# A change to a kernel

A Trainium2 kernel in raw Bass. Each change is traced through the code before it is run; then its result is given, and at the end why.

## The inputs

From the reference program:

~~~python
D_MODEL = 1024
BATCH = 1
SEQ = 256
DEPTH = 2
HEAD_DIM = 64
N_HEADS_SB = 8
N_HEADS_MOBA = 8
W_SB = N_HEADS_SB * HEAD_DIM
W_MOBA = N_HEADS_MOBA * HEAD_DIM
N_BRANCH = 2
IN_COLS = 3 * W_SB + 3 * W_MOBA + N_BRANCH * D_MODEL
SB_Q_BLOCK = 128
MOBA_BLOCK = 256
MOBA_TOPK = 3
MOBA_Q_CHUNK = 16
REL_BUCKETS = 32
REL_MAX_DIST = 128
D_FF = 3584
N_EXPERTS = 8
TOP_K = 2
D_FF_EXPERT = 3584
N_DENSE = (DEPTH + 1) // 2
N_MOE = DEPTH // 2
N_MOD = 6
EPS = 1e-6
NEG_INF = -1e30
kernel_name = 'hybrid_stickbreak_moba_moe_block'
_drawn_inputs = setup_inputs
def setup_inputs(seed: int = 0) -> dict:
    key = jax.random.key(seed)
    ks = jax.random.split(key, 20)
    f32 = jnp.float32
    def w(k, shape, fan_in, mult=1.0):
        return jax.random.normal(k, shape, f32) * (mult * fan_in ** -0.5)
    def gain(k, shape):
        return 1.0 + 0.05 * jax.random.normal(k, shape, f32)
    return {
        'x': jax.random.normal(ks[0], (BATCH, SEQ, D_MODEL), f32),
        'c': jax.random.normal(ks[1], (BATCH, D_MODEL), f32),
        'w_mod': w(ks[2], (DEPTH, D_MODEL, N_MOD * D_MODEL), D_MODEL, 0.5),
        'b_mod': 0.01 * jax.random.normal(ks[3], (DEPTH, N_MOD * D_MODEL), f32),
        'g_mix_pre': gain(ks[4], (DEPTH, D_MODEL)),
        'g_mix_post': gain(ks[5], (DEPTH, D_MODEL)),
        'g_ffn_pre': gain(ks[6], (DEPTH, D_MODEL)),
        'g_ffn_post': gain(ks[7], (DEPTH, D_MODEL)),
        'w_in': w(ks[8], (DEPTH, D_MODEL, IN_COLS), D_MODEL),
        'w_proj_sb': w(ks[9], (DEPTH, W_SB, D_MODEL), W_SB),
        'w_proj_moba': w(ks[10], (DEPTH, W_MOBA, D_MODEL), W_MOBA),
        'w_out': w(ks[11], (DEPTH, D_MODEL, D_MODEL), D_MODEL),
        'rel_bias': 0.5 * jax.random.normal(ks[12], (REL_BUCKETS, N_HEADS_MOBA), f32),
        'w1_dense': w(ks[13], (N_DENSE, D_MODEL, D_FF), D_MODEL),
        'w3_dense': w(ks[14], (N_DENSE, D_MODEL, D_FF), D_MODEL),
        'w2_dense': w(ks[15], (N_DENSE, D_FF, D_MODEL), D_FF),
        'w_router': w(ks[16], (N_MOE, D_MODEL, N_EXPERTS), D_MODEL),
        'w1_moe': w(ks[17], (N_MOE, N_EXPERTS, D_MODEL, D_FF_EXPERT), D_MODEL),
        'w3_moe': w(ks[18], (N_MOE, N_EXPERTS, D_MODEL, D_FF_EXPERT), D_MODEL),
        'w2_moe': w(ks[19], (N_MOE, N_EXPERTS, D_FF_EXPERT, D_MODEL), D_FF_EXPERT),
    }
def setup_inputs(seed=0):
    import zlib
    import numpy as np
    out = dict(_drawn_inputs(seed))
    spreads = {}
    factors = {}
    for name, (base, spread) in spreads.items():
        noise = np.random.default_rng([zlib.crc32(name.encode()), seed]).standard_normal(out[name].shape)
        drawn = base * np.exp(spread * noise) if base else spread * noise
        out[name] = __import__('jax').numpy.asarray(drawn.astype(out[name].dtype))
    for name, factor in factors.items():
        out[name] = (out[name] * factor).astype(out[name].dtype)
    return out
~~~

## The kernel

This version passes the check below. Parts that the changes do not touch are left out, as marked.

~~~python
from contextlib import ExitStack
import concourse.bass as bass
from concourse import mybir
F32 = mybir.dt.float32
F32R = mybir.dt.float32r
I32 = mybir.dt.int32
ALU = mybir.AluOpType
ACT = mybir.ActivationFunctionType
AX = mybir.AxisListType.X
P = 128
D = 1024
KC = D // P
S = 256
C = S // P
DH = 64
HEADS = 8
DEPTH = 2
NB = 512
UNIT = 2048
FF = 3584
FBLK = FF // NB
E = 8
# ... lines 23 to 27 left out
FFN_UNITS = 6 * FBLK
# ... lines 29 to 32 left out
FIRST = 8
# ... lines 34 to 41 left out
FFN_BASE = [0, 2 * FBLK]
# ... lines 43 to 46 left out
def _ring():
# ... lines 48 to 57 left out
    assert next(mods, None) is None
# ... lines 59 to 66 left out
def build(nc, x_d, c_d, mod_units, b_mod, g_rows, pre_units,
          rel_bias, w_router, moe_units, onehot_d, dist_scratch, xn_rows, y_rows, out_d):
    with ExitStack() as ctx:
# ... lines 70 to 90 left out
        qk = sb("qk", [P, 4 * 4 * S])
# ... lines 92 to 94 left out
        hid = qk[:, 0:C * NB].rearrange("p (c n) -> p c n", c=C)
        silu = qk[:, C * NB:2 * C * NB].rearrange("p (c n) -> p c n", c=C)
        rows = qk[:, 2048:3072]
# ... lines 98 to 111 left out
        ident = sb("ident", [P, P])
# ... lines 113 to 159 left out
        bank = [ps[:, i, :] for i in range(8)]
# ... lines 161 to 249 left out
        g_done = sem("g_done")
        gT_done = sem("gT_done")
        gh_done = sem("gh_done")
        gl_done = sem("gl_done")
# ... lines 254 to 267 left out
        gath_done = sem("gath_done")
        tokid_set = sem("tokid_set")
        rows_out = sem("rows_out")
        rows_in = sem("rows_in")
# ... lines 272 to 308 left out
        def wait_at_least(eng, semaphore, value):
            if not isinstance(value, int) or value > 0:
                eng.wait_ge(semaphore, value)
        def split_hi(act, s, r=0, halves=(0, 1)):
# ... lines 313 to 315 left out
            for h in halves:
                part = slice(h * D, (h + 1) * D)
                nc.scalar.activation(whi[:, home(s), part], raw[:, slot(s), part], ACT.Copy).then_inc(hi_done, 1)
        def split_lo(dve, s, r=0, halves=(0, 1)):
            if 0 in halves:
                wait_at_least(dve, unit_used, freed(s, r))
            for h in halves:
                part = slice(h * D, (h + 1) * D)
                dve.wait_ge(hi_done, splits(s, r) * 2 + (h + 1))
                nc.vector.tensor_tensor(wlo[:, home(s), part], raw[:, slot(s), part],
                                        whi[:, home(s), part].bitcast(F32), ALU.subtract).then_inc(lo_done, 1)
# ... lines 327 to 349 left out
        T_BANK = [None, (6, 4), (6, 4), (6, 0)]
# ... lines 351 to 362 left out
        def _(sp):
# ... lines 364 to 369 left out
            for pos, (kind, n) in enumerate(RING):
                if pos >= RAW:
# ... lines 372 to 374 left out
                    elif was == "unit":
# ... lines 376 to 393 left out
            def load_block(item, e, b):
                for j in range(6):
                    load(BLOCK0 + 6 + j, item * FBLK + b, moe_units[e * FFN_UNITS + b * 6 + (4 + j)])
# ... lines 397 to 400 left out
            def load_later_blocks(item, e, p=None):
                for b in range(2):
                    load_block(item, e, b)
                if p is not None:
                    store_rows(p)
                with sp.Fori(2, FBLK - 1) as b:
                    load_block(item, e, b)
            def load_down(item, prev, first):
                for j in range(2):
                    load(BLOCK0 + first + j, item * FBLK, moe_units[prev * FFN_UNITS + (FFN_UNITS - 2 + j)])
            def load_item(item, e, prev, p):
                for j in range(4):
                    load(BLOCK0 + j, item * FBLK, moe_units[e * FFN_UNITS + j])
                load_down(item, prev, 4)
                load_later_blocks(item, e, p)
# ... lines 416 to 424 left out
            last = sp.value_load(ctli[0:1, bass.ds(more + 2, 1)], min_val=0, max_val=E - 1)
            load_down(more + 1, last, 0)
# ... lines 427 to 434 left out
        def _(act):
            def first_norm():
# ... lines 437 to 448 left out
                def quarter(n, done):
                    part = slice(n * NB, (n + 1) * NB)
                    nc.scalar.activation(whi[:, home(0), part], raw[:, slot(0), part], ACT.Copy).then_inc(done, 1)
# ... lines 452 to 470 left out
            def square_y(q, i):
                c, half = divmod(i, 2)
                cols = slice(half * NB, (half + 1) * NB)
                if q == 1:
                    act.wait_ge(yadd_done, 4 * (FBLK - 1) + i + 1)
# ... lines 476 to 553 left out
            def mixer(l):
                base = MIX1 if l else MIX0
                def block_out(i):
# ... lines 557 to 563 left out
                    if l:
                        first = 2 * ((i + 1) % 2)
                    else:
                        first = 2 * i if i < 4 else 2 * (i % 2)
                    src = ps[:, first:first + 2, :]
# ... lines 569 to 572 left out
                    elif j in (2, 5):
# ... lines 574 to 629 left out
                for u in range(MIX_UNITS - 2):
# ... lines 631 to 640 left out
                    elif u < 20 and u % 2 == 1 and (l or u > 8):
# ... lines 642 to 656 left out
            def ffn_silu(n, t, units):
                for c in range(n):
                    act.wait_ge(unit_used, units)
                    wait_at_least(act, g_done, t * n + base_of[n])
                    nc.scalar.activation(silu[:, c, :], bank[c][:], ACT.Silu).then_inc(silu_done, 1)
            def ffn_ghi(n, t, c, out):
                act.wait_ge(gT_done, t * n + (base_of[n] + c + 1))
                nc.scalar.activation(out, bank[6 + c][:].rearrange("p (k t) -> p k t", k=4),
                                     ACT.Copy).then_inc(gh_done, 1)
            base_of = {2: FFN_BASE[0], 1: FFN_BASE[1]}
# ... lines 667 to 698 left out
            for t in range(1, FBLK):
# ... lines 700 to 722 left out
            def tokens(item, half):
                act.wait_ge(gath_done, item * 2 + (half + 1))
# ... lines 725 to 728 left out
            def expert_hi(item, half):
                ks = slice(4 * half, 4 * half + 4)
                act.wait_ge(h32e_done, item * KC + (4 * half + 4 - KC))
# ... lines 732 to 742 left out
            def item(n, p=None):
                if p is None:
# ... lines 745 to 751 left out
                r = n * FBLK
                for b in range(1 if p is None else 0, FBLK):
                    s0 = BLOCK0 + 6 * b
                    for j in range(6):
                        if b == FBLK - 1 and j == 4:
# ... lines 757 to 759 left out
                        if p is None and (b, j) == (1, 2):
                            ffn_ghi(1, 0, 0, expert_hidden(0)[0])
                        if j == 5:
                            ffn_ghi(1, n * FBLK + b, 0, expert_hidden(b)[0])
                        split_hi(act, s0 + j + LEAD, r)
                        if j == 1:
                            ffn_silu(1, n * FBLK + b, number(s0, r) + 2)
                        if (b, j) == (1, 0) and p is not None:
# ... lines 768 to 774 left out
            item(0)
            act.wait_ge(ctl_done, 1)
            more = act.value_load(ctli[0:1, 1:2], min_val=E - 1, max_val=ITEMS - 1)
            with act.Fori(0, more) as p:
                item(p + 1, p)
# ... lines 780 to 787 left out
        def _(dve):
# ... lines 789 to 796 left out
            def first_norm():
# ... lines 798 to 807 left out
                for k in range(KC):
# ... lines 809 to 815 left out
                    def quarter(n, ready, done):
                        part = slice(n * NB, (n + 1) * NB)
                        dve.wait_ge(ready, 1)
                        nc.vector.tensor_tensor(wlo[:, home(0), part], raw[:, slot(0), part],
                                                whi[:, home(0), part].bitcast(F32), ALU.subtract).then_inc(done, 1)
# ... lines 821 to 865 left out
            def gated_y(q, i):
# ... lines 867 to 869 left out
                if q == 1:
                    dve.wait_ge(yadd_done, 4 * (FBLK - 1) + i + 1)
# ... lines 872 to 903 left out
            def last_add(i):
# ... lines 905 to 907 left out
                dve.wait_ge(yadd_done, 4 * (FBLK - 1) + i)
# ... lines 909 to 1067 left out
            def ffn_g(n, t, units):
                for c in range(n):
                    dve.wait_ge(unit_used, units)
                    dve.wait_ge(silu_done, t * n + (base_of[n] + c + 1))
                    wait_at_least(dve, gT_done, t * n + base_of[n])
                    nc.vector.tensor_tensor(hid[:, c, :], silu[:, c, :], bank[(2 if n == 2 else 1) + c][:], ALU.mult)\
                        .then_inc(g_done, 1)
            def ffn_glo(n, t, c, hi, lo):
                dve.wait_ge(gh_done, t * n + (base_of[n] + c + 1))
                nc.vector.tensor_tensor(lo, bank[6 + c][:].rearrange("p (k t) -> p k t", k=4), hi.bitcast(F32),
                                        ALU.subtract).then_inc(gl_done, 1)
# ... lines 1079 to 1091 left out
            base_of = {2: FFN_BASE[0], 1: FFN_BASE[1]}
# ... lines 1093 to 1098 left out
            for whole, part in ((lower, lowerR), (nones[:], nonesR), (upper, upperR), (ones[:], onesR)):
                nc.vector.tensor_copy(part[:], whole).then_inc(onepass, 1)
# ... lines 1101 to 1109 left out
            for c in range(C):
# ... lines 1111 to 1115 left out
                nc.vector.tensor_tensor(hid[:, c, :], silu[:, c, :], bank[2 + c][:], ALU.mult).then_inc(g_done, 1)
# ... lines 1117 to 1119 left out
            for t in range(FBLK - 1):
                s0 = FFN0 + 4 + 6 * t
                for j in range(6):
# ... lines 1123 to 1125 left out
                    if j == 5 and t < FBLK - 2:
# ... lines 1127 to 1133 left out
                if t < FBLK - 2:
# ... lines 1135 to 1178 left out
            def expert_slots(item):
                nc.vector.tensor_copy(cur[:, 0, :], posI[:, :, bass.ds(item, 1)].rearrange("p c o -> p (c o)"))\
                    .then_inc(cur_done, 1)
                dve.wait_ge(cur_done, item + 1)
                slots_of(cur[:, 0, :])
            def expert_lo(item, half):
                ks = slice(4 * half, 4 * half + 4)
                dve.wait_ge(ehi_done, item * 2 + (half + 1))
                nc.vector.tensor_tensor(hlo[:, ks, 0:P], h32e[:, ks, :], hhi[:, ks, 0:P].bitcast(F32), ALU.subtract)\
                    .then_inc(elo_done, 1)
            def first_tokens(half):
                dve.wait_ge(gath_done, half + 1)
# ... lines 1191 to 1252 left out
            def item(n, p=None):
                if p is None:
# ... lines 1255 to 1259 left out
                r = n * FBLK
                for b in range(1 if p is None else 0, FBLK):
                    s0 = BLOCK0 + 6 * b
                    for j in range(6):
                        if b == FBLK - 1 and j == 4:
# ... lines 1265 to 1267 left out
                        if p is None and (b, j) == (1, 2):
                            ffn_glo(1, 0, 0, *expert_hidden(0))
                        if j == 5:
                            ffn_glo(1, n * FBLK + b, 0, *expert_hidden(b))
                        split_lo(dve, s0 + j + LEAD, r)
                        if j == 3:
                            ffn_g(1, n * FBLK + b, number(s0, r) + 4)
                        if p is None and b >= 3 and j < 4:
                            token_rows(4 * (b - 3) + j)
                        if (b, j) == (2, 1):
                            if p is None:
                                dve.wait_ge(gath_done, 2)
# ... lines 1280 to 1283 left out
            item(0)
            dve.wait_ge(ctl_done, 1)
            more = dve.value_load(ctli[0:1, 1:2], min_val=E - 1, max_val=ITEMS - 1)
            with dve.Fori(0, more) as p:
                item(p + 1, p)
# ... lines 1289 to 1329 left out
        def _(pool):
# ... lines 1331 to 1344 left out
            for tile, value in ((ident[:], 0.0), (upper, 1.0), (lower, -1.0)):
# ... lines 1346 to 1353 left out
            select(ident[:], ALU.not_equal, -1, 1, 0, 1.0).then_inc(const, 1)
# ... lines 1355 to 1442 left out
            def fetch(n):
                pool.wait_ge(idx_sb, n + 1)
                pool.wait_ge(gath_done, n * 2 + 2)
                wait_at_least(pool, spare_set, n)
                nc.gpsimd.tensor_tensor(spare[:], tokid[:, 0:1], tokid[:, 1:2], ALU.add).then_inc(spare_set, 1)
                nc.gpsimd.indirect_dma_start(rows, None, xn_rows, bass.IndirectOffsetOnAxis(ap=idx[:, 0:1], axis=0))\
                    .then_inc(rows_in, 16)
# ... lines 1450 to 1473 left out
            def add_rows(c, quarter, s=None):
                if s is not None:
                    pool.wait_ge(unit_used, number(s, more * FBLK) + 1)
# ... lines 1477 to 1479 left out
            last = BLOCK0 + 6 * (FBLK - 2)
# ... lines 1481 to 1487 left out
            add_rows(0, 3, last)
            for quarter in range(4):
                add_rows(1, quarter, last + 2 + 2 * quarter)
            last_norm()
        @block.tensor
        def _(pe):
            def three(out, a_hi, a_lo, b_hi, b_lo, first, last, check=True):
                kw = {} if check else {"skip_group_check": True}
                nc.tensor.matmul(out, a_hi, b_hi, start=first, stop=False, **kw)
                nc.tensor.matmul(out, a_lo, b_hi, start=False, stop=False, **kw)
                return nc.tensor.matmul(out, a_hi, b_lo, start=False, stop=last, **kw)
# ... lines 1499 to 1506 left out
            def transposes(n, c):
                if n < 3:
                    pe.wait_ge(xn_done, C * n + c + 1)
                elif c == 0:
                    pe.wait_ge(x_done, C * 2 + 1)
                rows_of = x if n == 3 else xn
                first = T_BANK[n][c] if n else c
                for half in range(2):
# ... lines 1515 to 1519 left out
                    for k in range(4):
                        kk = 4 * half + k
                        ins = nc.tensor.transpose(bank[first + (half if n else 2 * half)][:, k * P:(k + 1) * P],
                                                  rows_of[:, c, kk * P:(kk + 1) * P], ident[:])
                    ins.then_inc(xT_done, 1)
            def rows_half(s, a_hi, a_lo, kcs, out, first, last, c, between=None):
                w_hi, w_lo = unit(s, NB)
                cs = slice(c * P, (c + 1) * P)
                for k in range(4):
                    if c == 0 and k == 2:
                        rest(s)
                    if k == 2 and between is not None:
                        between()
                    ins = three(out, a_hi[:, kcs + k, cs], a_lo[:, kcs + k, cs], w_hi[:, k, :], w_lo[:, k, :],
                                first and k == 0, last and k == 3)
# ... lines 1535 to 1544 left out
            def phase_start(n, banks, added=0):
                s0 = NEXT[n]
                for c in range(C):
                    for j in range(4):
                        if j == 0:
                            ins = whole_half(n, c, bank[banks[0] + c])
                        else:
# ... lines 1552 to 1557 left out
                            def between():
                                transposes(n, 1)
                            ins = rows_half(s0 + j, hhi, hlo, 4 * (j % 2), bank[banks[j] + c], j == 2, j % 2 == 1, c,
                                            between if (c, j) == (0, 3) else None)
                        if c:
                            ins.then_inc(unit_used, 1)
                        elif n == 1 and j % 2:
                            ins.then_inc(first_up, 1)
            def gate_half(q, out, half):
                pe.wait_ge(gd_done, q + 1)
                for k in range(4):
                    column = gcol[:, 4 * half + k:4 * half + k + 1].broadcast_to([P, P])
                    ins = nc.tensor.transpose(out[:, k * P:(k + 1) * P], column, ident[:])
# ... lines 1571 to 1574 left out
            def mixer(l):
                base = MIX1 if l else MIX0
                def rows_step(s, a_hi, a_lo, kcs, banks, first, last, between=None):
                    w_hi, w_lo = unit(s, NB)
                    for c in range(C):
                        cs = slice(c * P, (c + 1) * P)
                        for k in range(4):
                            if c == 0 and k == 2:
                                rest(s)
                            ins = three(bank[banks[c]][:], a_hi[:, kcs + k, cs], a_lo[:, kcs + k, cs], w_hi[:, k, :],
                                        w_lo[:, k, :], first and k == 0, last and k == 3)
                        if c == 0 and between is not None:
                            between()
                    return ins
                def columns_step(s, kh, b2, between):
                    w_hi, w_lo = unit(s, NB)
                    for cc in range(4):
                        out = bank[b2 + cc // 2][:, (cc % 2) * S:(cc % 2 + 1) * S]
                        cols = slice(cc * P, (cc + 1) * P)
                        for k in range(4):
                            if cc == 0 and k == 2:
                                rest(s)
                            kk = 4 * kh + k
                            ins = three(out, w_hi[:, k, cols], w_lo[:, k, cols], hhi[:, kk, :], hlo[:, kk, :],
                                        kh == 0 and k == 0 and cc % 2 == 0, kh == 1 and k == 3, check=False)
                        if cc == 1:
                            between()
# ... lines 1602 to 1631 left out
                def scores(p):
                    if p == 0:
                        pe.wait_ge(onepass, 2)
                    for s in range(2):
                        z = bank[4 + 2 * (p % 2) + s]
                        rows = slice(s * DH, (s + 1) * DH)
                        b = 0 if p < 4 else 2
                        qT = qkT[rows, b, p % 4, :]
                        kT = qkT[rows, b + 1, p % 4, :]
# ... lines 1641 to 1649 left out
                def arguments(p):
                    for s in range(2):
                        z = bank[4 + 2 * (p % 2) + s]
                        if p < 4:
                            pe.wait_ge(lm_split, 8 * l + 2 * p + s + 1)
                            for part in (lm_hi[:, s, :], lm_lo[:, s, :]):
                                nc.tensor.matmul(z[:, 0:384], lowerR[:], part, start=False, stop=True,
                                                 skip_group_check=True)
                            for part in (lm_hi[:, s, S:384], lm_lo[:, s, S:384]):
                                ins = nc.tensor.matmul(z[:, P:S], nonesR[:], part, start=False, stop=True,
                                                       skip_group_check=True)
                            ins.then_inc(arg_done, 1)
                        else:
                            pe.wait_ge(mo_p, 2 * (8 * l + 2 * (p - 4) + s + 1))
                            nc.tensor.transpose(z[:, 0:P], eb[:, s, S:384], ident[:])
                            nc.tensor.transpose(z[:, P:S], eb[:, s, 0:P], ident[:])
                            nc.tensor.transpose(z[:, S:384], eb[:, s, P:S], ident[:]).then_inc(arg_done, 1)
                def weighted(p):
# ... lines 1668 to 1672 left out
                    for s in range(2):
                        rows = slice(s * DH, (s + 1) * DH)
                        cols = slice((2 * (p % 4) + s) * DH, (2 * (p % 4) + s + 1) * DH)
                        nc.tensor.matmul(out[rows, 0:S], vals[:, p // 4, 0, cols], at_p[:, s, 0:S], start=True, stop=True)
                        ins = nc.tensor.matmul(out[rows, P:S], vals[:, p // 4, 1, cols], at_p[:, s, S:384], start=False,
# ... lines 1678 to 1687 left out
                    if a < 8:
                        pe.wait_ge(blk_evac, BLK * l + NEED[l][a])
                        wait_at_least(pe, olo_done, 8 * l + a - 1 if a >= 2 else 0)
                        scores(a)
                for u in range(4 if l else 0, MIX_UNITS - 3):
                    s = base + u
                    def between():
                        attention(2 * u)
                    if u or l:
                        use(s)
                    if u < FIRST and l == 0:
                        pe.wait_ge(hlo_done, u + 1)
                        first_blocks(u).then_inc(unit_used, 1)
                    elif u < 20:
                        i, kh = divmod(u, 2)
                        j = ORDER[l][i]
                        if l:
                            b2 = 2 * ((i + 1) % 2)
                            if kh == 0:
                                pe.wait_ge(blk_evac, BLK * l + i - 1)
                        else:
                            b2 = 2 * (i % 2)
                            if kh == 0:
                                pe.wait_ge(blk_evac, i - 3 if i < 6 else i - 1)
                        if j in (0, 1, 3, 4):
                            ins = columns_step(s, kh, b2, between)
                        else:
                            ins = rows_step(s, hhi, hlo, 4 * kh, (b2, b2 + 1), kh == 0, kh == 1, between)
                        ins.then_inc(unit_used, 1)
                    elif u < 24:
                        half, branch = divmod(u - 20, 2)
                        if u == 20:
                            pe.wait_ge(blk_evac, BLK * l + 9)
                            pe.wait_ge(olo_done, 8 * l + 4)
                        if u == 21:
                            pe.wait_ge(blk_evac, BLK * (l + 1))
                            pe.wait_ge(olo_done, 8 * l + 8)
                            if l:
                                pe.wait_ge(wsum_done, 1)
                                nc.tensor.matmul(bank[7][:, 0:E], ones[:], wsum[:], start=True, stop=True)\
                                    .then_inc(off_ps, 1)
                        if u == 23:
                            pe.wait_ge(mg_evac, 8 * l + (4 if l else 2))
                        b0 = MERGE_BANK[l][u - 20]
                        rows_step(s, ohi, olo, 4 * branch, (b0, b0 + 1), True, True, between).then_inc(unit_used, 1)
                    else:
                        pe.wait_ge(mlo_done, 4 * l + 2)
                        pe.wait_ge(mg_evac, 8 * l + 4)
                        rows_step(s, hhi, hlo, 0, (2, 3), True, False).then_inc(unit_used, 1)
                    attention(2 * u + 1)
                    if u in (22, 24):
                        half = (u - 22) // 2
                        if l and u == 22:
                            pe.wait_ge(off_sb, 1)
                        for c in range(C):
                            pe.wait_ge(mg_evac, 8 * l + 4 * half + 3 + c)
                            if half:
                                pe.wait_ge(mlo_done, 4 * l + c + 1)
                            for k in range(4):
                                kk = 4 * half + k
                                ins = nc.tensor.transpose(bank[6 + c][:, k * P:(k + 1) * P],
                                                          merged[:, c, kk * P:(kk + 1) * P], ident[:])
                            ins.then_inc(mT_done, 1)
                    if u == 24:
                        gate_rows(2 * l)
                for c in range(C):
                    for u in range(MIX_UNITS - 3, MIX_UNITS):
                        s = base + u
                        kh, half = divmod(u - 24, 2)
                        if c == 0:
                            use(s)
                        if u == 25 and c == 0:
                            pe.wait_ge(mg_evac, 8 * l + 6)
                        if u == 26:
                            pe.wait_ge(mlo_done, 4 * l + 3 + c)
                        def between():
                            transposes(2 * l + 1, 0)
                        ins = rows_half(s, hhi, hlo, 4 * kh, bank[(4 if half else 2) + c], kh == 0, kh == 1, c,
                                        between if (c, u) == (1, MIX_UNITS - 1) else None)
                        if c:
# ... lines 1768 to 1774 stand in the diff
                    cs = slice(c * P, (c + 1) * P)
                    for k in range(4):
                        if c == 0 and k == 2:
# ... lines 1778 to 1784 stand in the diff
                for k in range(4):
                    ins = nc.tensor.transpose(bank[6 + c][:, k * P:(k + 1) * P], hid[:, c, k * P:(k + 1) * P], ident[:])
                ins.then_inc(gT_done, 1)
            def dense_down(t, s, r, b):
                pe.wait_ge(gl_done, t * 2 + 2)
                pe.wait_ge(silu_done, t * 2 + 4)
                pe.wait_ge(yadd_done, t * 4 + 4)
                for part in range(2):
                    use(s + part, r)
                    w_hi, w_lo = unit(s + part, D)
                    for c in (1, 0) if part else (0, 1):
                        for half in range(2):
                            cols = slice(half * NB, (half + 1) * NB)
                            for k in range(2):
                                if k and half == 0:
                                    rest(s + part, r)
                                hk = hidden_half(b).start + 2 * part + k
                                cs = slice(c * P, (c + 1) * P)
                                ins = three(bank[(0 if c else 4) + half][:], ohi[:, hk, cs], olo[:, hk, cs],
                                            w_hi[:, k, cols], w_lo[:, k, cols], part == 0 and k == 0,
                                            part == 1 and k == 1)
                            if part and not (c == 0 and half):
                                ins.then_inc(yp_done, 1)
                            if not part and (c, half) in ((0, 1), (1, 1)):
                                if c:
                                    ins.then_inc(unit_used, 1)
                                hidden_T(2, t + 1, c)
                    if part:
                        ins.then_inc(unit_used, 1)
            def dense_end():
                t = FBLK - 2
                s0 = MIX1 - 4
                def piece(s, c, part, b, half, first, last):
                    w_hi, w_lo = unit(s, D)
                    for k in range(2):
                        if c == 0 and half == 0 and k == 1:
                            rest(s)
                        hk = hidden_half(b).start + 2 * part + k
                        cs = slice(c * P, (c + 1) * P)
                        ins = three(bank[Y_BANK[1][2 * c + half]], ohi[:, hk, cs], olo[:, hk, cs],
                                    w_hi[:, k, half * NB:(half + 1) * NB], w_lo[:, k, half * NB:(half + 1) * NB],
                                    first and k == 0, last and k == 1)
                    return ins
                pe.wait_ge(gl_done, t * 2 + 2)
                pe.wait_ge(silu_done, t * 2 + 4)
                pe.wait_ge(yadd_done, t * 4 + 4)
                use(s0)
                for c in range(C):
                    for half in range(2):
                        ins = piece(s0, c, 0, t, half, True, False)
                    if c:
                        ins.then_inc(unit_used, 1)
                    hidden_T(2, t + 1, c)
                for c in range(C):
                    for n in range(1, 4):
                        if c == 0:
                            use(s0 + n)
                        if n == 2:
                            pe.wait_ge(gl_done, t * 2 + 3 + c)
                        for half in range(2):
                            ins = piece(s0 + n, c, n % 2, t + n // 2, half, False, n == 3)
                            if n == 3 and not (c and half):
                                ins.then_inc(yh_done, 1)
                            if n == 3 and c and half == 0:
# ... lines 1849 to 1855 stand in the diff
                for k in range(2):
                    if k:
                        rest(s, r)
                    kk = 2 * part + k
                    for half in range(2):
# ... lines 1861 to 1866 stand in the diff
            pe.wait_ge(cond_in, 16)
            for half in range(2):
                nc.tensor.matmul(bank[6 + half], ones[0:1, :], gate[0:1, half * NB:(half + 1) * NB], start=True,
                                 stop=True).then_inc(cond_ps, 1)
            pe.wait_ge(rel_in, 32)
            nc.tensor.matmul(bank[5][0:HEADS, 0:DIST], relx, onehot, start=True, stop=True).then_inc(dist_ps, 1)
            pe.wait_ge(const, 8)
            pe.wait_ge(small_in, 16 * 2)
            nc.tensor.transpose(bank[4][:, 0:DEPTH * MODS], rowsM, ident[0:DEPTH * MODS, 0:DEPTH * MODS])\
                .then_inc(cols_ps, 1)
            nc.tensor.transpose(bank[4][:, P:P + 64], rowsB, ident[0:64, 0:64]).then_inc(cols_ps, 1)
            for c in range(C):
                transposes(0, c)
            mixer(0)
            phase_start(1, (0, 0, 2, 2))
            for c in range(C):
                hidden_T(2, 0, c)
            for t in range(FBLK - 1):
                s0 = FFN0 + 4 + 6 * t
                for j in range(6):
                    if j == 0:
                        pe.wait_ge(silu_done, t * 2 + 2)
                        pe.wait_ge(yadd_done, t * 4 + 2)
                    if j == 2:
                        pe.wait_ge(g_done, t * 2 + 2)
                    if j < 4:
                        up(2, s0 + j, 0, j % 2, 2 * (j // 2))
                    if j == 4 and t < FBLK - 2:
                        if t == 3:
                            pe.wait_ge(gate_sb, 4)
                        dense_down(t, s0 + 4, 0, t)
                    if t == 3 and j in (0, 2):
                        if j:
                            pe.wait_ge(gate_sb, 3)
                        gate_half(1, bank[7], j // 2)
            dense_end()
            phase_start(2, (2, 2, 0, 0), 4 * FBLK)
            mixer(1)
            pe.wait_ge(gate_sb, 6)
            def keep_busy(count):
                for i in range(count):
                    nc.tensor.matmul(bank[2][:, 0:P], ones[:], nones[:], start=True, stop=True)
            for c in range(C):
                if c:
                    gate_rows(3)
                    transposes(3, c)
                for k in range(KC):
                    pe.wait_ge(h32b if k >= 4 else h32a, KC * 2 + 4 * c + 4)
                    ins = nc.tensor.matmul(bank[4][:, c * E:(c + 1) * E], h32[:, k, c * P:(c + 1) * P], wrA[:, k, :],
                                           start=k == 0, stop=k == KC - 1)
            ins.then_inc(lg_done, 1)
            keep_busy(7)
            pe.wait_ge(tokid_set, 1)
            pe.wait_ge(mem_done, 1)
            pe.wait_ge(onepass, 4)
            b5 = bank[5]
            nc.tensor.matmul(b5[:, 0:C * E], upperR[:], memR[:].rearrange("p c e -> p (c e)"), start=True, stop=True)
            nc.tensor.matmul(b5[:, E:2 * E], onesR[:], memR[:, 0, :], start=False, stop=True, skip_group_check=True)\
                .then_inc(pos_done, 1)
            nc.tensor.matmul(bank[1][:, 0:E], onesR[:], memR[:, 0, :], start=True, stop=False)
            nc.tensor.matmul(bank[1][:, 0:E], onesR[:], memR[:, 1, :], start=False, stop=True).then_inc(pos_done, 1)
            def gather(item, half):
                pe.wait_ge(gat_done, item * 2 + 2)
                for k in range(4):
                    kk = 4 * half + k
                    for c in range(C):
                        ins = nc.tensor.matmul(bank[2 + 2 * half + k // 2][:, (k % 2) * P:(k % 2 + 1) * P],
                                               xn[:, c, kk * P:(kk + 1) * P], gat[:, c, :], start=c == 0, stop=c == C - 1)
# ... lines 1935 to 1946 stand in the diff
                    ins = nc.tensor.matmul(bank[7][:, S:S + 1], gat[:, c, :], tokid[:, c:c + 1], start=c == 0,
                                           stop=c == C - 1)
                ins.then_inc(idx_ps, 1)
            pe.wait_ge(xn_done, C * 4)
            for half in range(2):
                gather(0, half)
            def item(n, p=None):
                r = n * FBLK
                for b in range(FBLK):
                    t = n * FBLK + b
                    apart = p is None and b == 0
                    s0 = MOE0 if apart else BLOCK0 + 6 * b
                    for j in range(4 if apart else 6):
                        if b == 0 and j < 2:
                            pe.wait_ge(elo_done, n * 2 + (j + 1))
                        if j == 0:
                            pe.wait_ge(silu_done, t + base_of[1])
                        if j == 2:
                            pe.wait_ge(g_done, t + base_of[1])
                            if apart:
                                pe.wait_ge(cnt_sb, 1)
# ... lines 1968 to 1987 stand in the diff
            with pe.Fori(0, more) as p:
                item(p + 1, p)
            r = more * FBLK + FBLK
            pe.wait_ge(gl_done, r + base_of[1])
            g_hi, g_lo = expert_hidden(FBLK - 1)
            for half in range(2):
                cols = slice(half * NB, (half + 1) * NB)
                for j in range(2):
                    if half == 0:
                        use(BLOCK0 + j, r)
                        rest(BLOCK0 + j, r)
                    w_hi, w_lo = unit(BLOCK0 + j, D)
                    for k in range(2):
                        ins = three(bank[4 + half][:], g_hi[:, 2 * j + k, :], g_lo[:, 2 * j + k, :], w_hi[:, k, cols],
                                    w_lo[:, k, cols], False, j == 1 and k == 1, check=False)
                ins.then_inc(drained, 1)
                if half == 0:
                    pe.wait_ge(gat_done, more * 2 + 6)
                    for c in range(C):
                        ins = nc.tensor.transpose(bank[7][:, c * P:(c + 1) * P], gat[:, c, :], ident[:])
                    ins.then_inc(gatT_ps, 1)
            pe.wait_ge(gatT_sb, 1)
            pe.wait_ge(h32e_done, more * KC + KC)
            for half in range(2):
                ks = slice(4 * half, 4 * half + 4)
                pe.wait_ge(yhi_done, half + 1)
                pe.wait_ge(ylo_done, half + 1)
                for c in range(C):
                    out = bank[(0 if c else 2) + half][:].rearrange("p (a n) -> p a n", a=4)
                    nc.tensor.matmul(out, gatT[:, c, :], yhi[:, ks, :], start=True, stop=False)
                    nc.tensor.matmul(out, gatT[:, c, :], ylo[:, ks, :], start=False, stop=True).then_inc(comb_ps, 1)
def _bucket_onehot():
    import numpy as np
    table = np.zeros((BUCKETS + 1, DIST), np.float32)
    exact = BUCKETS // 2
    for i in range(DIST):
        dist = i - (P - 1)
        if dist < 0:
            table[BUCKETS, i] = 1
        elif dist < exact:
            table[dist, i] = 1
        else:
            large = exact + int(np.float32(np.log(np.float32(dist) / np.float32(exact)))
                                / np.float32(np.log(128 / exact)) * np.float32(BUCKETS - exact))
            table[min(large, BUCKETS - 1), i] = 1
    return table
def _tiles(w, rows, cols):
    import numpy as np
    r, n = w.shape
    w = w.reshape(r // rows, rows // P, P, n // cols, cols).transpose(0, 3, 2, 1, 4)
    return np.ascontiguousarray(w.reshape(r // rows, n // cols, P, rows // P * cols))
def _mixer_units(layer, w_in, w_psb, w_pmo, w_out):
    import numpy as np
    if layer:
        order = [2, 6, 0, 1, 3, 4, 5, 7, 8, 9]
        first = _tiles(w_in, 512, NB)[:, order].transpose(1, 0, 2, 3).reshape(-1, P, UNIT)
    else:
        halves = _tiles(w_in[:, UNIT:], 512, NB).transpose(1, 0, 2, 3).reshape(-1, P, UNIT)
        first = np.concatenate([w_in[:, :UNIT].reshape(FIRST, P, UNIT), halves])
    proj = np.stack([_tiles(w_psb, 512, NB)[0], _tiles(w_pmo, 512, NB)[0]], axis=1).reshape(-1, P, UNIT)
    return np.concatenate([first, proj, _tiles(w_out, 512, NB).reshape(-1, P, UNIT)])
def _ffn_units(w1, w3, w2):
    import numpy as np
    up1, up3, down = _tiles(w1, 512, NB), _tiles(w3, 512, NB), _tiles(w2, 256, D)[:, 0]
    units = []
    for b in range(FBLK + 1):
        if b < FBLK:
            units += [up1[0, b], up1[1, b], up3[0, b], up3[1, b]]
        if b:
            units += [down[2 * b - 2], down[2 * b - 1]]
    return np.stack(units)
def _layout(inputs):
    import numpy as np
    w_mod = inputs["w_mod"]
    columns = w_mod.transpose(0, 2, 1).reshape(DEPTH * MODS, P, D)
    mods = np.stack([np.concatenate([columns[m], columns[n]], axis=1) for m, n in MOD_COLUMNS])
    mixers = [_mixer_units(layer, *(inputs[k][layer] for k in ("w_in", "w_proj_sb", "w_proj_moba", "w_out")))
              for layer in range(DEPTH)]
    dense = _ffn_units(*(inputs[k][0] for k in ("w1_dense", "w3_dense", "w2_dense")))
    moe = np.concatenate([_ffn_units(*(inputs[k][0, e] for k in ("w1_moe", "w3_moe", "w2_moe"))) for e in range(E)])
# ... lines 2068 to 2075 left out
def kernel(**inputs):
# ... lines 2077 to 2087 left out
    rows = nc.dram_tensor("xn_rows", (S, D), F32, kind="Internal").ap()
    sums = nc.dram_tensor("y_rows", (ITEMS * P, D), F32, kind="Internal").ap()
    build(nc, *args, scratch, rows, sums, out)
    r = run(nc, [arrays], core_ids=[0])
    return r.results[0]["out_0"]
~~~

## The check

Each version is built for the chip and then run in the instruction-level simulator with its race detector on. The run must end, and the outputs must be finite and agree with the reference within bounds. A version can fail by a data race, a semaphore race, a deadlock, NaN or inf, wrong values, a read of memory that it has not written, or a refusal by the build. The simulator fills memory that was never written with NaN and refuses most reads of bytes that still belong to an earlier tile.

## Change 1, to the kernel above

~~~diff
--- before.py
+++ after.py
@@ -1768,7 +1768,7 @@
                             ins.then_inc(unit_used, 1)
                         elif u > 25:
                             ins.then_inc(yh_done, 1)
-            def up(n, s, r, kh, banks):
+            def up(n, s, r, kh, banks, between=None):
                 use(s, r)
                 w_hi, w_lo = unit(s, NB)
                 for c in range(n):
@@ -1778,7 +1778,16 @@
                             rest(s, r)
                         ins = three(bank[banks + c][:], hhi[:, 4 * kh + k, cs], hlo[:, 4 * kh + k, cs], w_hi[:, k, :],
                                     w_lo[:, k, :], kh == 0 and k == 0, kh == 1 and k == 3)
+                        if between is not None:
+                            between(k)
                 ins.then_inc(unit_used, 1)
+            def hidden_one(t, k):
+                if k == 0:
+                    pe.wait_ge(g_done, t + (base_of[1] + 1))
+                    wait_at_least(pe, gl_done, t + base_of[1])
+                ins = nc.tensor.transpose(bank[6][:, k * P:(k + 1) * P], hid[:, 0, k * P:(k + 1) * P], ident[:])
+                if k == 3:
+                    ins.then_inc(gT_done, 1)
             def hidden_T(n, t, c):
                 pe.wait_ge(g_done, t * n + (base_of[n] + c + 1))
                 wait_at_least(pe, gl_done, t * n + (base_of[n] + c - (n - 1)))
@@ -1849,7 +1858,7 @@
                                 transposes(2, 0)
                         if c:
                             ins.then_inc(unit_used, 1)
-            def expert_down(s, r, part, b, first=False, last=False):
+            def expert_down(s, r, part, b, first=False, last=False, between=None):
                 use(s, r)
                 w_hi, w_lo = unit(s, D)
                 g_hi, g_lo = expert_hidden(b)
@@ -1861,6 +1870,8 @@
                         cols = slice(half * NB, (half + 1) * NB)
                         ins = three(bank[4 + half][:], g_hi[:, kk, :], g_lo[:, kk, :], w_hi[:, k, cols],
                                     w_lo[:, k, cols], first and k == 0, last and k == 1, check=False)
+                        if between is not None:
+                            between(2 * k + half)
                 ins.then_inc(unit_used, 1)
             base_of = {2: FFN_BASE[0], 1: FFN_BASE[1]}
             pe.wait_ge(ones_set, 1)
@@ -1935,12 +1946,13 @@
                     if k == 1:
                         ins.then_inc(gpair_done, 1)
                 ins.then_inc(gath_done, 1)
-            def rows_T(item, half):
-                pe.wait_ge(rows_in, item * 16)
-                for k in range(4):
-                    kk = 4 * half + k
-                    ins = nc.tensor.transpose(bank[2 + half][:, k * P:(k + 1) * P], rows[:, kk * P:(kk + 1) * P], ident[:])
-                ins.then_inc(gath_done, 1)
+            def row_one(item, half, k):
+                if k == 0:
+                    pe.wait_ge(rows_in, item * 16)
+                kk = 4 * half + k
+                ins = nc.tensor.transpose(bank[2 + half][:, k * P:(k + 1) * P], rows[:, kk * P:(kk + 1) * P], ident[:])
+                if k == 3:
+                    ins.then_inc(gath_done, 1)
             def slot_tokens(n):
                 pe.wait_ge(gat_done, n * 2 + 4)
                 for c in range(C):
@@ -1968,20 +1980,22 @@
                         if p is None and (b, j) == (1, 2):
                             pe.wait_ge(gate_sb, 8)
                             hidden_T(1, 0, 0)
+                        def between(k):
+                            if j == 3:
+                                row_one(n + 1, b - 4, k)
+                            elif not apart:
+                                hidden_one(t, k)
                         if j < 4:
-                            up(1, s0 + j, r, j % 2, j // 2)
+                            up(1, s0 + j, r, j % 2, j // 2, between if b in (4, 5) and j == 3 else None)
                         if (b, j) == (3, 0):
                             slot_tokens(n)
-                        if b in (4, 5) and j == 2:
-                            rows_T(n + 1, b - 4)
                         if j == 4:
                             pe.wait_ge(gl_done, t + base_of[1])
                             if b == 1 and p is not None:
                                 pe.wait_ge(yrow_done, p * 2 + 2)
                         if j >= 4:
-                            expert_down(s0 + j, r, j - 4, b - 1 if b else FBLK - 1, (b, j) == (1, 4), (b, j) == (0, 5))
-                        if j == 4:
-                            hidden_T(1, t, 0)
+                            expert_down(s0 + j, r, j - 4, b - 1 if b else FBLK - 1, (b, j) == (1, 4), (b, j) == (0, 5),
+                                        between if j == 5 else None)
             item(0)
             pe.wait_ge(ctl_done, 1)
             more = pe.value_load(ctli[0:1, 1:2], min_val=E - 1, max_val=ITEMS - 1)
~~~

### Trace

1. The diff, hunk by hunk.
 - `up` gains `between`, called as `between(k)` after each `three`. It touches bank `banks + c`, `hhi`/`hlo`, `unit_used`.
 - New `hidden_one(t, k)`: one quarter of `hidden_T(1, t, 0)`. It touches bank 6, `hid`, `g_done`, `gl_done`, `gT_done`.
 - `expert_down` gains `between`, called with `2 * k + half`. It touches banks 4 and 5.
 - `rows_T` becomes `row_one(item, half, k)`. It touches banks 2 and 3, `rows`, `rows_in`, `gath_done`.
 - In `item`, the row transposes move from after `up` of j=2 into `up` of j=3 (b=4,5), and the hidden transposes move from after j=4 into `expert_down` of j=5.

2. Indices. With n=1, `up` runs c=0 only, so `between` gets k=0,1,2,3 once each. In `expert_down`, k=0 gives 0,1 and k=1 gives 2,3. Both helpers wait at k=0 and increment at k=3, so each old group still has four transposes, one pair of waits and one increment. For b=4, k=3: `kk` = 3, bank 2, columns 384 to 511. For b=5, k=3: `kk` = 7, bank 3, `rows[:, 896:1024]`. These are the old addresses, operands and dtypes.

3. Does the closure select the right helper? `between` is called immediately, so its `j`, `b` and `t` are current. At j=3 it is passed only for b in (4, 5). At j=5 it takes the `elif`; j=5 exists only when `apart` is false, since `range(4 if apart else 6)`. Block 0 of item 0 keeps its `hidden_T(1, 0, 0)` at (1,2). Hence gT_done gets one increment per t: 15 at (1,2), 16 at (1,5), and 21 at (6,5) for item 0, with base 14. This matches `ffn_ghi`'s `t * n + (base_of[n] + c + 1)`.

4. Is the wrong instruction given the unit_used increment? `ins` in `up` and `expert_down` is local, and the helpers assign their own `ins`. The closing `ins.then_inc(unit_used, 1)` therefore lands on the last matmul of the unit, although a transpose is issued after it. The count stays one per unit, and the weight halves of that unit are not read by the trailing transpose. The slot release is sound.

5. Does an open accumulation group suffer? Bank 1 is open in `up` j=3 across units j=2 and j=3, while the transposes go to bank 2 or 3. Banks 4 and 5 are open through the expert's down products, while transposes go to bank 6. The Trainium skill's PSUM page says that a first matmul clears the bits of its own 2 KiB bank only. No partial sum is lost, and the quarters of bank 6 are not accumulated.

6. Bank 6 and its readers. `ffn_ghi` and `ffn_glo` read bank 6, and glo follows `gh_done`. At k=0 `hidden_one` waits `gl_done` for t + 14, which means that t groups of the MoE plus the dense 14 have been read. For t=1 this is 15, which the glo at (1,2) produces. All later writes follow on the same queue, so no PE write meets the readers. `hid` is written by `ffn_g(t)`; the transpose waits `g_done` t + 15, and the next write waits `gT_done` t + 15. Both directions are covered.

7. Could `ffn_ghi(b)` now overwrite an operand of unit j=5? Its release comes from the fourth transpose, issued after the last j=5 matmul. The Trainium skill's TensorE page gives matmuls start and end in program order. The release therefore also implies that every j=5 read of `expert_hidden(b - 1)` has ended. The old release came before those reads, so this side tightens.

8. Is there a cycle at j=5? ACT at (b,5) waits `gT_done` before `split_hi(act, s0 + 5 + LEAD, r)`, and DVE waits `gh_done` before its `split_lo` of the same unit. PE now gives `gT_done` only after `use(s0 + 5)` and `rest`. The cycle would need LEAD = 0; with LEAD of at least 1, unit s0+5 is split in an earlier step.
 The definition of LEAD is left out. The printed ends constrain it: PE's drain uses `BLOCK0` and `BLOCK0 + 1` in the next round, i.e. positions 42 and 43 after `BLOCK0`, while the last split in an item is position 41 + LEAD. SP loads exactly these two by `load_down(more + 1, last, 0)`. The special case `b == FBLK - 1 and j == 4` also sits where position 40 + LEAD would become 42. Both fit LEAD = 2, though code after the loops is partly unseen.

9. Trip with LEAD = 2, b=4: at j=3 ACT and DVE have split s0+5; DVE then runs `ffn_g`, which waits for four used units and gives `g_done`. PE finishes j=3 and j=4, runs the first product of j=5, passes `g_done`, finishes `rest`, and gives `gT_done`. ACT at j=5 proceeds, then DVE. Splits at j=4 wait for earlier slots, and no unit after s0+4 is needed for them on this path, since PE reaches j=5 as before. No cycle appears.

10. The row path. At (3,0) `slot_tokens(n)` feeds `idx`; `fetch(n)` waits `gath_done` 2n+2 and raises `rows_in` to 16(n+1). `row_one(n + 1, 0, 0)` waits for 16(n+1): for n=0 that is 16, for n=7 it is 128. Does the fetch need anything later than unit s0+3 of b=4? The printed waits of `fetch` are `idx_sb`, `gath_done` and `spare_set`, and none of the counts that `fetch(n)` waits for needs that unit. The first write into bank 2 happens later than before, so the earlier reader has, if anything, more time; the order itself comes from the chain through `elo_done` at b=0 of the item, since those hidden inputs derive from the earlier evacuation.

11. Who waits on the later `gath_done`? `tokens` waits for `item * 2 + (half + 1)`; where it is called for n+1 is left out. The release needs unit s0+3 instead of s0+2, which with LEAD = 2 is split at j=1. A call placed before that split in the same block would stall, but the unit's activation order is otherwise met by a call at j=1 after the split or later. `rows` is refilled only after `gath_done` 2n+2, which still comes from the last of the eight transposes, so that overwrite is closed.

12. Pool's tail: `add_rows(1, 0, last + 2)` is released by unit `BLOCK0 + 32`. The second row group now runs inside unit 33 rather than just before it. In neither place did unit 32's increment cover that group, so no implied order through that increment is withdrawn by the move. Later add_rows waits name units 34 and up, after the transposes. The body of `add_rows` is unseen.

13. `rows_T` has no remaining caller in the printed part; `hidden_T` keeps its dense callers and (1,2). `base_of` is bound before the first call of `hidden_one`. `up(2, ...)` leaves `between` as None.

14. Weighing: no wait is lost, each increment count is kept, and banks stay disjoint. The riskiest new relation is `gT_done` depending on unit s0+5, a possible hang only if the splits do not run ahead; the drain's two units point to LEAD = 2, and `split_hi(act, s0 + j + LEAD, r)` closes it on that value. The unseen placement of `tokens` is a smaller remainder. The forecast is a pass.

Verdict before the run: it passes the check (chance of passing: 88 in 100).

### Result

The version passed the check. It also gave the right result on a Trainium2 chip.

## Why change 1 passed

A near version failed with a data race:

~~~text
RaceCondition: Single-core race (core 0)
READ(qk) without proper synchronization with prior op WRITE(qk) that updates rows_in to 16, but this READ only waited on rows_in >= 0. The prior op is SDMA packets on SWDGE queue 0 (qPoolDynamic) engines 0,1,2,3,4,5,6,7,8,9,10,11,12,13,14,15 (#0 on engine 0).
Prior Instruction I-5293 :  PL DMACopy out=[dt.float32@qk_set+2048:[[4096, 128], [1, 1024]]] in=[dt.float32@xn_rows_set:[[1024, 256], [1, 1024]], dt.uint32@idx_set:[[1, 128], [1, 1]], R[Pool_last_index_5291]] queue=qPoolDynamic mode=Copy oob_is_err=True cce_op=AluOpType.bypass single_packet=False ant_dge_precooked=False  update:S[rows_in]+=16
[cut]
~~~

From that version to this one:

~~~diff
--- before.py
+++ after.py
@@ -1779,6 +1779,6 @@
                         ins = three(bank[banks + c][:], hhi[:, 4 * kh + k, cs], hlo[:, 4 * kh + k, cs], w_hi[:, k, :],
                                     w_lo[:, k, :], kh == 0 and k == 0, kh == 1 and k == 3)
-                    if between is not None:
-                        between(k)
+                        if between is not None:
+                            between(k)
                 ins.then_inc(unit_used, 1)
             def hidden_one(t, k):
~~~

`row_one` and `hidden_one` are safe only when called with every k: the wait sits under `if k == 0:` and the increment under `if k == 3:`. In `up` the pair `if between is not None:` / `between(k)` is at the depth of `ins = three(...)`, inside `for k in range(4)`. With n = 1 the helper is therefore called with 0, 1, 2 and 3. The first call executes `pe.wait_ge(rows_in, item * 16)`, the last releases `gath_done`.

In the near version the pair stood one level out, after the k loop. It ran once per `up`, with k left at 3. `row_one(n + 1, b - 4, 3)` then skipped the wait, issued one transpose of `rows` and still incremented `gath_done`. The message fits: `rows` is `qk[:, 2048:3072]`, the writer I-5293 fills `qk_set+2048` and takes `rows_in` to 16, and the read "only waited on rows_in >= 0". The message does not print the reading instruction; the transpose in `row_one` is the likely one. The three missing quarters of the bank would also have been wrong; not run.

The deciding rule, from the message and the code: a read of DMA-written bytes must be ordered after that DMA's full completion, here by the wait on `rows_in`. The Trainium skill's DMA page says the same: the full completion increment means the data has landed.

The trace in hindsight. The forecast was right. Step 2 decided it: k takes 0, 1, 2, 3 once each, so "both helpers wait at k=0 and increment at k=3" holds. Step 10 matched `rows_in` 16 for n=0 with the fetch. One phrase of step 2 is false: "one pair of waits" holds for the hidden group only, since `rows_T` and `row_one` have the single wait on `rows_in`; the conclusion does not depend on it. Steps 8, 9 and 11 rest on LEAD = 2, inferred because its definition is left out; step 10 leans on an unprinted evacuation of bank 2; step 11 leaves the call of `tokens` open, and step 12 the body of `add_rows`. The pass settles that no hang or race follows from these in the simulated run, though not the value of LEAD itself.

To carry over. When a group of instructions is split into callbacks whose wait runs only at the first index and whose increment only at the last, check by indentation that the call sits in the loop that supplies every index.
